# A change to a kernel

A Trainium2 kernel in Tile for eight cores. Each change is traced through the code before it is run; then its result is given, and at the end why.

## The inputs

From the reference program:

~~~python
D_MODEL = 1024
BATCH = 1
SEQ = 512
DEPTH = 2
LRU_WIDTH = D_MODEL // 2
LRU_BLOCKS = 8
LRU_BLOCK = LRU_WIDTH // LRU_BLOCKS
CONV_WIDTH = 4
LRU_C = 8.0
RET_HEADS = 8
RET_DIM = 64
RET_WIDTH = RET_HEADS * RET_DIM
RET_CHUNK = 128
RET_THETA = 10000.0
AB_IN = 2 * LRU_WIDTH + 4 * RET_WIDTH
AB_OUT = LRU_WIDTH + RET_WIDTH
NSA_HEADS = 16
NSA_KV_GROUPS = 4
NSA_HEAD_DIM = 64
NSA_REP = NSA_HEADS // NSA_KV_GROUPS
KV_WIDTH = NSA_KV_GROUPS * NSA_HEAD_DIM
CMP_LEN = 32
CMP_STRIDE = 16
SLC_LEN = 64
SLC_TOPK = 16
WINDOW = 512
NSA_QBLOCK = 32
ROPE_THETA = 500000.0
ROT_DIM = NSA_HEAD_DIM // 4
NSA_IN = NSA_HEADS * NSA_HEAD_DIM + 6 * KV_WIDTH + 3 * NSA_HEADS
FFN_HIDDEN = ((8 * D_MODEL // 3 + 255) // 256) * 256
EPS = 1e-6
NEG = -1e30
BIG = 1e30
N_EVEN = (DEPTH + 1) // 2
N_ODD = DEPTH // 2
kernel_name = 'hybrid_rglru_retention_nsa'
~~~

The reference program's inputs, by name, type and shape, before any split over the cores:

~~~text
x: bfloat16 [1, 512, 1024]
attn_norm: bfloat16 [2, 1024]
ab_w_in: bfloat16 [1, 1024, 3072]
conv_w: bfloat16 [1, 4, 512]
conv_b: bfloat16 [1, 512]
gate_a_w: bfloat16 [1, 8, 64, 64]
gate_a_b: bfloat16 [1, 512]
gate_x_w: bfloat16 [1, 8, 64, 64]
gate_x_b: bfloat16 [1, 512]
lru_lambda: bfloat16 [1, 512]
ab_w_out: bfloat16 [1, 1024, 1024]
nsa_w_in: bfloat16 [1, 1024, 2608]
cmp_pe_k: bfloat16 [1, 32, 64]
cmp_k_w1: bfloat16 [1, 2048, 64]
cmp_k_w2: bfloat16 [1, 64, 64]
cmp_pe_v: bfloat16 [1, 32, 64]
cmp_v_w1: bfloat16 [1, 2048, 64]
cmp_v_w2: bfloat16 [1, 64, 64]
nsa_w_out: bfloat16 [1, 1024, 1024]
ffn_norm: bfloat16 [2, 1024]
ffn_w1: bfloat16 [2, 1024, 2816]
ffn_w3: bfloat16 [2, 1024, 2816]
ffn_w2: bfloat16 [2, 2816, 1024]
final_norm: bfloat16 [1024]
~~~

## The kernel

This version passes the check below. Parts that the changes do not touch are left out, as marked.

~~~python
import math
import numpy as np
import ml_dtypes
import concourse.bass as bass
from concourse import mybir
BF = mybir.dt.bfloat16
F32 = mybir.dt.float32
AF = mybir.ActivationFunctionType
OP = mybir.AluOpType
AX = mybir.AxisListType
GROUP = [list(range(8))]
EPS = 1e-6
BIGNEG = -float(2.0 ** 100)
CORES = ("core_a", "core_b", "hbm")
def input_shard_spec():
    return {
        "x": (None, CORES, None),
        "conv_w": (None, None, CORES),
        "conv_b": (None, CORES),
        "gate_a_w": (None, CORES, None, None),
        "gate_a_b": (None, CORES),
        "gate_x_w": (None, CORES, None, None),
# ... lines 23 to 27 left out
def _bf(a):
    return np.ascontiguousarray(a).astype(ml_dtypes.bfloat16)
def _tables():
    t = {}
    t["ident"] = np.eye(128)
    k = np.arange(128)[:, None]
    q = np.arange(128)[None, :]
# ... lines 35 to 65 left out
    t["q31"] = np.repeat(q31, 2, 1)
    names = ["ident", "rcos", "rsin", "rperm", "ncos", "nsin", "nperm", "mask", "maskc", "q31"]
    cols, off = {}, 0
    for n in names:
        cols[n] = (off, t[n].shape[1])
        off += t[n].shape[1]
    big = np.concatenate([t[n] for n in names], 1)
    dec = np.zeros((8, 128, 512))
    for h in range(8):
        lg = math.log1p(-(2.0 ** (-5.0 - h)))
        d = np.arange(512)[None, :] - np.arange(128)[:, None]
        dec[h] = np.where(d >= 0, np.exp(np.maximum(d, 0) * lg), 0.0)
    return cols, _bf(big), _bf(dec.reshape(8 * 128, 512))
def kernel(tc, ins, outs):
    nc = tc.nc
    cols, big_np, dec_np = _tables()
    big_d = nc.inline_tensor(big_np, name="const_tables")
    dec_d = nc.inline_tensor(dec_np, name="const_decay")
    nbig = big_np.shape[1]
    out = outs[0]
    def gate(dma, after):
        tc.add_manual_dep(dma.ins, after.ins.name,
                          mybir.DependencyInfo(mybir.DependencyClass.Sync, mybir.DependencyReason.DATA),
                          reason="pace weight loads")
    from contextlib import ExitStack
    with ExitStack() as st:
        W = st.enter_context(tc.sbuf_pool(name="weights", bufs=1))
        T = st.enter_context(tc.sbuf_pool(name="work", bufs=1))
        T2 = st.enter_context(tc.sbuf_pool(name="work2", bufs=2))
        st.enter_context(tc.manual_schedule(engines={mybir.EngineType.Activation, mybir.EngineType.SP, mybir.EngineType.DVE}))
        pid = nc.sync.partition_id()
        xm = T.tile([64, 1024], BF, name="xm")
        nc.sync.dma_start(out=xm[:], in_=ins["x"][0])
        gain_r = W.tile([40, 128], BF, name="gain_r")
        nc.scalar.dma_start(out=gain_r[0:16], in_=ins["attn_norm"].rearrange("l (k p) -> (l k) p", p=128))
        big = W.tile([128, nbig], BF, name="big")
        nc.sync.dma_start(out=big[:, 0:128], in_=big_d[:, 0:128])
        nab = cols["rperm"][0] + 128
        def tab(n):
            o, w = cols[n]
            return big[:, o:o + w]
        ident = tab("ident")
        small = W.tile([128, 16], BF, name="small")
        nc.vector.memset(small[:], 0.0)
        gw = W.tile([128, 128], BF, name="gw")
        nc.vector.memset(gw[:], 0.0)
        nc.scalar.dma_start(out=small[64:128, 6:7], in_=ins["lru_lambda"].rearrange("o c -> c o"), allow_slow_non_contiguous=True)
        wab = W.tile([128, 8, 384], BF, name="wab")
        dec = W.tile([128, 512], BF, name="dec")
        pe_r = W.tile([32, 128], BF, name="pe_r")
        order = [1, 0, 2, 3, 5, 4]
        def load_wab(i):
            eng, p_ = nc.sync, pid
            return eng.dma_start(
                out=wab[:, :, i * 64:(i + 1) * 64],
                in_=ins["ab_w_in"][0, :, bass.ds(p_ * 64 + order[i] * 512, 64)].rearrange("(k p) c -> p k c", p=128))
# ... lines 122 to 129 left out
        def load_late():
            r = [nc.sync.dma_start(out=big[:, 128:nab], in_=big_d[:, 128:nab]), load_wab(5), load_wab(4)]
            r.append(nc.sync.dma_start(out=dec[:], in_=dec_d[bass.ds(pid * 128, 128), :]))
            nc.sync.dma_start(out=gain_r[16:32], in_=ins["ffn_norm"].rearrange("l (k p) -> (l k) p", p=128))
            nc.sync.dma_start(out=gain_r[32:40], in_=ins["final_norm"].rearrange("(k p) -> k p", p=128))
            nc.sync.dma_start(out=pe_r[:, 0:64], in_=ins["cmp_pe_k"][0])
            nc.sync.dma_start(out=pe_r[:, 64:128], in_=ins["cmp_pe_v"][0])
            return r
        ones = W.tile([128, 128], BF, name="ones")
        nc.vector.memset(ones[:], 1.0)
        avg = W.tile([128, 128], BF, name="avg")
        nc.vector.memset(avg[:], 1.0 / 1024)
        ones_f = W.tile([128, 1], F32, name="ones_f")
        nc.vector.memset(ones_f[:], 1.0)
        eps = W.tile([128, 1], F32, name="eps")
        nc.vector.memset(eps[:], EPS)
        avgf = W.tile([128, 1], F32, name="avgf")
        nc.vector.memset(avgf[:], 1.0 / 128)
        avg64 = W.tile([128, 128], BF, name="avg64")
        nc.vector.memset(avg64[:], 1.0 / 64)
        wos, w1, w3 = {}, {}, {}
        w2 = W.tile([128, 8, 3, 1024], BF, name="w2")
        w2s = [w2, w2]
        wn = W.tile([128, 8, 518], BF, name="wn")
        c1 = W.tile([128, 32, 128], BF, name="c1")
        c2k = W.tile([128, 128], BF, name="c2k")
        nc.vector.memset(c1[:], 0.0)
        nc.vector.memset(c2k[:], 0.0)
        c2v = W.tile([128, 64], BF, name="c2v")
        nc.vector.memset(c2v[:], 0.0)
        hid2 = W.tile([128, 8, 64], BF, name="hid2")
        nc.gpsimd.memset(hid2[:], 0.0)
        def load_wo():
            r = []
            wo = wos[0] = W.tile([128, 8, 1024], BF, tag="wo", name="wo")
            for q in range(4):
                for half in range(2):
                    r.append(nc.sync.dma_start(
                        out=wo[half * 64:half * 64 + 64, 2 * q:2 * q + 2],
                        in_=ins["ab_w_out"][0, half * 512 + q * 128:half * 512 + q * 128 + 128, :].rearrange("(r p) n -> p r n", p=64)))
            return r
        def load_w13(l):
            w1[l] = W.tile([128, 8, 352], BF, tag="w1", name="w1")
            w3[l] = W.tile([128, 8, 352], BF, tag="w3", name="w3")
            return [nc.sync.dma_start(out=w[l][:, 4 * h:4 * h + 4], in_=ins[n][l, 512 * h:512 * h + 512].rearrange("(k p) f -> p k f", p=128))
                    for h in range(2) for w, n in ((w1, "ffn_w1"), (w3, "ffn_w3"))]
        def load_w2(l, j, lo=0, hi=8):
            kk = 96 if j == 2 else 128
            return [nc.sync.dma_start(out=w2s[l][0:kk, c, j], in_=ins["ffn_w2"][l, c * 352 + j * 128:c * 352 + j * 128 + kk, :]) for c in range(lo, hi)]
        src_n = ins["nsa_w_in"][0]
        def re_n(a):
            return a.rearrange("(k p) c -> p k c", p=128)
        def load_wn(js):
            r = []
            g64 = (pid // 2) * 64
            for i, j in ((128, 2), (192, 4), (256, 0), (320, 1), (384, 3), (448, 5)):
                if i in js:
                    r.append(nc.sync.dma_start(out=wn[:, :, i:i + 64], in_=re_n(src_n[:, bass.ds(g64 + (1024 + j * 256), 64)])))
            return r
        def load_wq():
            return [nc.sync.dma_start(out=wn[:, :, 0:128], in_=re_n(src_n[:, bass.ds(pid * 128, 128)])),
                    nc.sync.dma_start(out=wn[:, :, 512:518], in_=re_n(src_n[:, bass.ds(pid * 6 + 2560, 6)]), allow_slow_non_contiguous=True)]
        ntr = cols["mask"][0]
        def load_ntab(i):
            a, b = ((nab, ntr), (ntr, nbig))[i]
            return [nc.sync.dma_start(out=big[:, a:b], in_=big_d[:, a:b])]
        def load_cmp():
            r = []
            for h in range(2):
                r.append(nc.sync.dma_start(out=c1[0:64, 16 * h:16 * h + 16, 0:64], in_=ins["cmp_k_w1"][0, 1024 * h:1024 * h + 1024].rearrange("(l d) e -> d l e", d=64)))
                r.append(nc.sync.dma_start(out=c1[64:128, 16 * h:16 * h + 16, 64:128], in_=ins["cmp_v_w1"][0, 1024 * h:1024 * h + 1024].rearrange("(l d) e -> d l e", d=64)))
            r.append(nc.sync.dma_start(out=c2k[0:64, 0:64], in_=ins["cmp_k_w2"][0]))
            r.append(nc.sync.dma_start(out=c2v[64:128, :], in_=ins["cmp_v_w2"][0]))
            return r
        def load_wno():
            wno = wos[1] = W.tile([128, 8, 1024], BF, tag="wo", name="wno")
            return [nc.sync.dma_start(out=wno[:, 2 * i:2 * i + 2], in_=ins["nsa_w_out"][0, 256 * i:256 * i + 256].rearrange("(r p) n -> p r n", p=128)) for i in range(4)]
        def paced(mm, load):
            for d in load():
                gate(d, mm)
        def prime(func):
            d = T2.tile([1, 1], F32, tag="prime", name="prime")
            nc.scalar.activation(d[:], ones_f[0:1], func)
        def load_wno():
            wno = wos[1] = W.tile([128, 8, 1024], BF, tag="wo", name="wno")
            return [nc.sync.dma_start(out=wno[:, 4 * i:4 * i + 4], in_=ins["nsa_w_out"][0, 512 * i:512 * i + 512].rearrange("(r p) n -> p r n", p=128)) for i in range(2)]
        qq = W.tile([128, 2, 512], BF, name="qq")
        kk = W.tile([128, 2, 512], BF, name="kk")
        kvc = W.tile([128, 512], BF, name="kvc")
        va = W.tile([128, 4, 2, 65], BF, name="va")
        kcp = W.tile([128, 128], BF, name="kcp")
        ge = W.tile([128, 128], BF, name="ge")
        vca = W.tile([128, 65], BF, name="vca")
        gt = W.tile([128, 4, 6], F32, name="gt")
        for t in (qq, kk):
            nc.gpsimd.memset(t[64:128], 0.0)
        pc = W.tile([128, 8, 128], BF, name="pc")
# ... lines 227 to 231 left out
        nc.gpsimd.memset(va[:], 1.0)
        hT = T.tile([128, 8, 64], F32, name="hT")
        gT = W.tile([128, 40], F32, name="gT")
        def bcast_t(ap):
            return ap.unsqueeze(2).to_broadcast([128, 8, 64])
        def bcast_k(ap):
            return ap.unsqueeze(1).to_broadcast([128, 8, 64])
        last = {}
        def warm(P, src, n):
            ps = P.tile([128, 512], F32, tag="m", bufs=4, name="warm")
            for i in range(n):
                nc.tensor.matmul(ps[:, 0:src.shape[-1]], ident, src, start=True, stop=True)
        def gather(P, gi, produce, late=None, early=None):
            hall = [T.tile([128, 2, 8, 64], BF, tag=f"hall{i}", bufs=2, name=f"hall{i}") for i in range(4)]
            rall = T.tile([128, 8, 64], F32, tag="rall", bufs=2, name="rall")
            rtall = T.tile([128, 8], F32, tag="rtall", bufs=2, name="rtall")
            dsts = hall + [rall] + ([rtall] if gi < 2 else [])
            with tc.collective(replica_groups=GROUP, shared_outs=[t[:] for t in dsts], sems=len(dsts)) as cc:
                ps = P.tile([128, 65], F32, tag="S", bufs=3, name="nrm")
                incs = []
                sqs = []
                def stat(q):
                    for k in range(2):
                        nc.tensor.matmul(ps[:, 0:64], avg[:], sqs[q][:, k], start=(q == 0 and k == 0), stop=(q == 3 and k == 1), skip_group_check=True)
                    if gi < 2:
                        for t in range(2):
                            for k in range(2):
                                nc.tensor.matmul(ps[t * 64:t * 64 + 64, 64:65], sqs[q][:, k], avg[:, 0:1], start=False, stop=(q == 3 and k == 1), skip_group_check=True)
                for q in range(4):
                    a, b = 2 * q, 2 * q + 2
                    O = produce(q)
                    if q:
                        stat(q - 1)
                    if gi == 0:
                        nc.vector.tensor_copy(hT[:, a:b], O)
                    else:
                        nc.vector.tensor_tensor(hT[:, a:b], hT[:, a:b], O, OP.add)
                    hb = T.tile([128, 2, 64], BF, tag=f"hb{q}", name=f"hb{q}")
                    nc.vector.tensor_tensor(hb[:], hT[:, a:b], gT[:, gi * 8 + a:gi * 8 + b].unsqueeze(2).to_broadcast([128, 2, 64]), OP.mult)
                    incs.append(cc.remote_dma_broadcast_einops(hall[q][:], hb[:], remote_sem=cc.sems[q], repeat="R p k f -> S p k R f"))
                    sq = T.tile([128, 2, 64], BF, tag=f"sq{q}", name=f"sq{q}")
                    nc.scalar.activation(sq[:], hT[:, a:b], AF.Square)
                    sqs.append(sq)
                cc.wait_inc(cc.sems[0], incs[0], acquire=[hall[0][:]])
                if early:
                    early(hall)
                stat(3)
                w = 65 if gi < 2 else 64
                std = T.tile([128, 65], F32, tag="std", name="std")
                nc.scalar.activation(std[:, 0:w], ps[:, 0:w], AF.Sqrt, bias=eps[:])
                rstd = T.tile([128, 65], F32, tag="rstd", name="rstd")
                rec = nc.vector.reciprocal(rstd[:, 0:w], std[:, 0:w])
                if late:
                    paced(rec, late)
                incs.append(cc.remote_dma_broadcast_einops(rall[:], rstd[:, 0:64], remote_sem=cc.sems[4], repeat="R p f -> S p R f"))
                if gi < 2:
                    incs.append(cc.remote_dma_broadcast_einops(rtall[:].unsqueeze(2), rstd[:, 64:65], remote_sem=cc.sems[5], repeat="R p f -> S p R f"))
                if gi == 0:
                    warm(P, hb[:].rearrange("p k t -> p (k t)"), 14)
                for i, t in list(enumerate(dsts))[1:]:
                    cc.wait_inc(cc.sems[i], incs[i], acquire=[t[:]])
            last["rt"] = rtall
            return hall, rall[:].rearrange("p a b -> p (a b)")
        def hk(hall, k):
            return hall[k // 2][:, k % 2]
        def tok_scale():
            rt = T.tile([128, 4], F32, tag="rt", bufs=2, name="rt")
            for i in range(2):
                nc.vector.tensor_copy(rt[i * 64:i * 64 + 64], last["rt"][i * 64:i * 64 + 64, i::2])
            return rt
        def alltoall(dst, src):
            with tc.collective(replica_groups=GROUP, shared_outs=[dst[:]], sems=1) as cc:
                (recv,) = cc.sems
                inc = cc.remote_dma_broadcast_einops(dst[:], src[:], remote_sem=recv, rearrange="R p S f -> S p R f")
                cc.wait_inc(recv, inc, acquire=[dst[:]])
        class Ffn:
            chunks = ((0, 128), (1, 128), (2, 96))
            def __init__(self, P, l):
                self.P, self.l, self.AB = P, l, {}
            def mms(self, hall, j, ks):
                if j not in self.AB:
                    self.AB[j] = [self.P.tile([128, 512], F32, tag="m", bufs=4, name=n) for n in "AB"]
                m = self.chunks[j][1]
                for ps, w in zip(self.AB[j], (w1[self.l], w3[self.l])):
                    for k in ks:
                        nc.tensor.matmul(ps[0:m, :], w[:, k, j * 128:j * 128 + m], hk(hall, k), start=(k == 0), stop=(k == 7))
            def early(self, hall):
                self.mms(hall, 0, range(2))
                self.mms(hall, 1, range(2))
        def ffn(P, f, hall, rall, pace={}):
            l = f.l
            prime(AF.Silu)
            hrs = [T.tile([128, 8, 64], BF, tag=f"hr{j}", bufs=2, name=f"hr{j}") for j in range(3)]
            with tc.collective(replica_groups=GROUP, shared_outs=[t[:] for t in hrs], sems=3) as cc:
                incs = []
                for j, m in f.chunks:
                    f.mms(hall, j, range(2, 8) if j < 2 else range(8))
                    A, B = f.AB[j]
                    s1 = T2.tile([128, 512], F32, tag="s1", name="s1")
                    nc.vector.tensor_tensor(s1[0:m], A[0:m, :], rall[0:m], OP.mult)
                    s2 = T2.tile([128, 512], F32, tag="silu", name="silu")
                    nc.scalar.activation(s2[0:m], s1[0:m], AF.Silu)
                    nc.vector.tensor_tensor(s2[0:m], s2[0:m], rall[0:m], OP.mult)
                    hid = hid2 if j == 2 else T.tile([128, 8, 64], BF, tag=f"hid{j}", name=f"hid{j}")
                    op = nc.vector.tensor_tensor(hid[0:m].rearrange("p s t -> p (s t)"), s2[0:m], B[0:m, :], OP.mult)
                    if ("hid", j) in pace:
                        paced(op, pace["hid", j])
                    incs.append(cc.remote_dma_broadcast_einops(hrs[j][:], hid[:], remote_sem=cc.sems[j], rearrange="R p S f -> S p R f"))
                prime(AF.Sqrt)
                for j in range(3):
                    cc.wait_inc(cc.sems[j], incs[j], acquire=[hrs[j][:]])
            O = [P.tile([128, 4, 64], F32, tag="S", bufs=3, name=f"O{i}") for i in range(2)]
            def mm2(j, kk, ms):
                for m in ms:
                    for c in range(8):
                        mm = nc.tensor.matmul(O[m // 4][:, m % 4], w2s[l][0:kk, c, j, m * 128:m * 128 + 128], hrs[j][0:kk, c],
                                              start=(j == 0 and c == 0 and m % 4 == 0), stop=(j == 2 and c == 7), skip_group_check=True)
            def produce(q):
                if q == 0:
                    mm2(0, 128, range(8))
                    mm2(1, 128, range(8))
                mm2(2, 96, range(2 * q, 2 * q + 2))
                return O[q // 2][:, 2 * q % 4:2 * q % 4 + 2]
            return produce
        def out_proj(P, recv, w, load=None):
            O = [P.tile([128, 4, 64], F32, tag="S", bufs=3, name=f"O{i}") for i in range(2)]
            def produce(q):
                for m in range(2 * q, 2 * q + 2):
                    for c in range(8):
                        nc.tensor.matmul(O[m // 4][:, m % 4], w[:, c, m * 128:m * 128 + 128], recv[:, c, :], start=(c == 0), stop=(c == 7))
                return O[q // 2][:, 2 * q % 4:2 * q % 4 + 2]
            return produce
        prime(AF.Sqrt)
        with tc.psum_pool(name="p0", bufs=1) as P:
            gp = P.tile([128, 40], BF, tag="m", bufs=4, name="gp")
            nc.tensor.transpose(gp[:, 0:16], gain_r[0:16], ident[0:16, 0:16])
            nc.vector.tensor_copy(gT[:, 0:16], gp[:, 0:16])
            def produce(q):
                xT = P.tile([128, 2, 64], BF, tag="m", bufs=4, name=f"xT{q}")
                for k in range(2):
                    nc.tensor.transpose(xT[:, k], xm[:, (2 * q + k) * 128:(2 * q + k) * 128 + 128], ident[0:64, 0:64])
                return xT[:]
            hall, rall = gather(P, 0, produce, lambda: load_late() + load_wo() + load_w13(0) + load_w2(0, 0, 0, 5))
        sm = W.tile([128, 12], F32, name="sm")
        lam = slice(64, 128)
        nlam, alam, e1, l1, sp, cneg, cpos = (sm[lam, i:i + 1] for i in range(7))
        hb = sm[:, 7:8]
        sf = W.tile([128, 16], F32, name="sf")
        nc.vector.tensor_copy(sf[:], small[:])
        nc.vector.tensor_scalar(hb, sf[:, 5:6], 0.5, None, OP.mult)
        nc.vector.tensor_scalar(nlam, small[lam, 6:7], -1.0, None, OP.mult)
        nc.vector.tensor_tensor(alam, nlam, small[lam, 6:7], OP.min)
# ... lines 384 to 387 left out
        dg = W.tile([128, 4, 128], BF, name="dg")
        for k in range(4):
            nc.gpsimd.tensor_scalar(dg[:, k], ident, sf[:, k:k + 1], None, OP.mult)
        abr = T.tile([128, 8, 64], BF, tag="rcv", name="rcv")
        with tc.psum_pool(name="pab", bufs=1) as P, tc.sbuf_pool(name="ab", bufs=1) as B:
            xyp = B.tile([128, 516], BF, name="xyp")
            nc.gpsimd.memset(xyp[:, 0:3], 0.0)
            xc = B.tile([128, 512], BF, name="xc")
            nc.gpsimd.memset(xc[:], 0.0)
            pA = P.tile([128, 512], F32, name="pA")
            pB = P.tile([128, 512], F32, name="pB")
            pC = P.tile([128, 512], F32, name="pC")
            pV = P.tile([128, 4, 64], F32, name="pV")
            def proj(i, ps, ks=range(8)):
                for k in ks:
                    nc.tensor.matmul(ps[:], wab[:, k, i * 128:i * 128 + 128], hk(hall, k), start=(k == 0), stop=(k == 7))
            sr = B.tile([128, 512], F32, name="sr")
            nc.gpsimd.tensor_tensor(sr[:], tab("rsin"), rall, OP.mult)
# ... lines 406 to 409 left out
            cr = B.tile([128, 512], F32, name="cr")
            nc.vector.tensor_tensor(cr[:], tab("rcos"), rall, OP.mult)
            wvm = W.tile([128, 8], F32, name="wvm")
            nc.vector.tensor_reduce(wvm[:], wab[:, :, 320:384], AX.X, OP.add)
            nc.vector.tensor_scalar(wvm[:], wvm[:], 1.0 / 64, None, OP.mult)
            wv = W.tile([128, 8, 64], BF, name="wv")
            nc.gpsimd.tensor_tensor(wv[:], wab[:, :, 320:384], wvm[:].unsqueeze(2).to_broadcast([128, 8, 64]), OP.subtract)
            proj(1, pB, range(2, 8))
            t1 = B.tile([128, 512], BF, name="t1")
            nc.vector.tensor_tensor(t1[:], pB[:], cr[:], OP.mult)
            t2 = B.tile([128, 512], BF, name="t2")
            nc.vector.tensor_tensor(t2[:], pB[:], sr[:], OP.mult)
            pD = P.tile([128, 512], F32, tag="s2", name="pD")
# ... lines 423 to 426 left out
            pG = P.tile([128, 512], F32, tag="s2", name="pG")
# ... lines 428 to 433 left out
            pR = P.tile([128, 512], F32, tag="s0", name="pR")
            nc.tensor.matmul(pR[:], ident, t1[:], start=True, stop=False)
            nc.tensor.matmul(pR[:], tab("rperm"), t2[:], start=False, stop=True)
            th = B.tile([128, 512], F32, name="th")
            nc.scalar.activation(th[:], pG[:], AF.Tanh, bias=hb, scale=0.5)
            qr = B.tile([64, 512], BF, name="qr")
            kr = B.tile([64, 512], BF, name="kr")
            gs = B.tile([64, 512], F32, name="gs")
# ... lines 442 to 444 left out
            tt = B.tile([128, 512], F32, name="tt")[64:128]
            nc.scalar.activation(tt[:], th[64:128], AF.Tanh, bias=cpos, scale=cpos)
            nc.vector.tensor_scalar(tt[:], tt[:], 0.0, None, OP.max)
            thg = B.tile([64, 512], F32, name="thg")
            nc.scalar.activation(thg[:], gs[:], AF.Tanh, scale=0.5)
            aa = B.tile([64, 512], F32, name="aa")
            nc.scalar.activation(aa[:], th[64:128], AF.Exp, bias=cneg, scale=cneg)
            prime(AF.Sqrt)
            n1 = B.tile([64, 512], F32, name="n1")
            nc.scalar.activation(n1[:], tt[:], AF.Sqrt, scale=0.25)
            ix = B.tile([64, 512], F32, name="ix")
            nc.gpsimd.tensor_scalar(ix[:], th[0:64], 1.0, None, OP.add)
            nc.gpsimd.tensor_tensor(ix[:], ix[:], xc[0:64], OP.mult)
            pO = P.tile([128, 4, 64], F32, name="pO")
            vb = B.tile([128, 4, 64], BF, name="vb")
            sds = []
            for J in range(4):
# ... lines 462 to 466 left out
                pS = P.tile([128, 512], F32, tag=f"s{(J + 1) % 3}", name="pS")
                nc.tensor.matmul(pS[:, 0:n], kr[:, J * 128:J * 128 + 128], qr[:, J * 128:512], start=True, stop=True)
                sd = B.tile([128, n], BF, name=f"sd{J}")
# ... lines 470 to 475 left out
            osq = B.tile([128, 4, 64], F32, name="osq")
# ... lines 477 to 481 left out
            gv = B.tile([128, 4], F32, name="gv")
# ... lines 483 to 485 left out
            gel = B.tile([64, 512], BF, name="gel")
# ... lines 487 to 490 left out
            on = B.tile([128, 4, 64], BF, name="on")
            nc.vector.tensor_tensor(on[:], pO[:], gv[:].unsqueeze(2).to_broadcast([128, 4, 64]), OP.mult)
            pT = P.tile([64, 512], BF, tag="s2", name="pT")
            for b in range(4):
                nc.tensor.transpose(pT[:, b * 128:b * 128 + 128], on[:, b], ident)
            pW = P.tile([128, 512], F32, tag="s1", name="pW")
            for i in range(10):
                nc.tensor.matmul(pW[:, 0:256], ident, on[:].rearrange("p a b -> p (a b)"), start=True, stop=True)
            hh = B.tile([64, 512], F32, name="hh")
            nc.vector.tensor_tensor_scan(hh[:], aa[:], ix[:], 0.0, OP.mult, OP.add)
            ab = B.tile([128, 8, 64], BF, name="ab")
            nc.vector.tensor_tensor(ab[64:128].rearrange("p a b -> p (a b)"), pT[:], sg[:], OP.mult)
            fin = nc.vector.tensor_tensor(ab[0:64].rearrange("p a b -> p (a b)"), hh[:], gel[:], OP.mult)
            paced(fin, lambda: load_w2(0, 0, 5, 8))
            alltoall(abr, ab)
            gp2 = P.tile([128, 40], BF, tag="s0", name="gp2")
            nc.tensor.transpose(gp2[:], gain_r[:], ident[0:40, 0:40])
            nc.vector.tensor_copy(gT[:, 16:40], gp2[:, 16:40])
        P = st.enter_context(tc.psum_pool(name="main", bufs=1))
        f0 = Ffn(P, 0)
        hall, rall = gather(P, 2, out_proj(P, abr, wos[0]), lambda: load_w2(0, 1) + load_w2(0, 2, 0, 2), f0.early)
# ... lines 512 to 515 left out
        def bank(n):
            return P.tile([128, 512], F32, tag="m", bufs=4, name=n)
        pnsa = {}
        def nproj(hall, n, ks):
            if n not in pnsa:
                pnsa[n] = bank(n)
            c = {"pQ": 0, "pK": 128, "pKV": 256}[n]
            for k in ks:
                nc.tensor.matmul(pnsa[n][:], wn[:, k, c:c + 128], hk(hall, k), start=(k == 0), stop=(k == 7))
        def nsa_early(hall):
            nproj(hall, "pQ", range(2))
            nproj(hall, "pK", range(2))
        hall, rall = gather(P, 1, prod, lambda: load_wn((256, 320)) + load_cmp() + load_wn((384, 448)) + load_ntab(1) + load_wno() + load_w13(1) + load_w2(1, 0) + load_w2(1, 1, 0, 4), nsa_early)
        prime(AF.Exp)
        orc = T.tile([128, 8, 64], BF, tag="rcv", name="rcv")
        with tc.sbuf_pool(name="nsa", bufs=1) as B:
            if True:
                cr = B.tile([128, 512], F32, name="ncr")
                nc.vector.tensor_tensor(cr[:], tab("ncos"), rall, OP.mult)
                sr = B.tile([128, 512], F32, name="nsr")
                nc.gpsimd.tensor_tensor(sr[:], tab("nsin"), rall, OP.mult)
                rt = tok_scale()
                rth = B.tile([128, 4], F32, name="rth")
                nc.vector.tensor_scalar(rth[:], rt[:], 0.5, None, OP.mult)
                pQ, pK = pnsa["pQ"], pnsa["pK"]
                def rot_mul(src):
                    a1 = B.tile([128, 512], BF, tag="a1", bufs=2, name="a1")
                    a2 = B.tile([128, 512], BF, tag="a2", bufs=2, name="a2")
                    nc.vector.tensor_tensor(a1[:], src[:], cr[:], OP.mult)
                    nc.vector.tensor_tensor(a2[:], src[:], sr[:], OP.mult)
                    return a1, a2
                def rot_add(a, dst, sc):
                    pp = P.tile([128, 512], F32, tag="S", bufs=3, name="rp")
                    nc.tensor.matmul(pp[:], ident, a[0][:], start=True, stop=False)
                    nc.tensor.matmul(pp[:], tab("nperm"), a[1][:], start=False, stop=True)
                    for h in range(2):
                        nc.scalar.activation(dst[0:64, h], pp[64 * h:64 * h + 64, :], AF.Copy, scale=sc)
                nproj(hall, "pQ", range(2, 8))
                aq = rot_mul(pQ)
                nproj(hall, "pK", range(2, 8))
                ak = rot_mul(pK)
                nproj(hall, "pKV", range(4))
                rot_add(aq, qq, 0.125)
                nproj(hall, "pKV", range(4, 6))
                rot_add(ak, kk, 1.0)
                nproj(hall, "pKV", range(6, 8))
                pKV, pCb = pnsa["pKV"], bank("pCb")
                nc.vector.tensor_tensor(kvc[:], pKV[:], rall, OP.mult)
                def values_in(b):
                    pv = P.tile([128, 134], F32, tag="S", bufs=3, name="pv")
                    for k in range(8):
                        nc.tensor.matmul(pv[:], hk(hall, k)[:, 2 * b:2 * b + 2, :].rearrange("p a t -> p (a t)"), wn[:, k, 384:518], start=(k == 0), stop=(k == 7))
                    nc.scalar.activation(va[:, b, :, 0:64], pv[:, 0:128].rearrange("p (a c) -> p a c", a=2), AF.Copy, scale=rt[:, b:b + 1])
                    nc.scalar.activation(gt[:, b], pv[:, 128:134], AF.Tanh, scale=rth[:, b:b + 1])
                    if b == 3:
                        nc.gpsimd.tensor_scalar(gt[:], gt[:], 0.5, 0.5, OP.mult, OP.add)
                        nc.gpsimd.tensor_tensor(gt[:, 0, 0:6:3], gt[:, 0, 0:6:3], tab("q31"), OP.mult)
                y, z, cb = (B.tile([128, w_], F32, name=n_) for n_, w_ in (("cy", 31), ("cz", 31), ("cb", 1)))
                k1, k2 = (B.tile([128, 31], BF, name=n_) for n_ in ("k1", "k2"))
                peT = B.tile([128, 32], BF, name="peT")
                pCm, pKc, pVc, pKp, pBias = (pCb[:, a_:b_] for a_, b_ in ((0, 31), (64, 95), (128, 192), (192, 223), (256, 257)))
                def cmp_a():
                    pT = P.tile([128, 32], BF, tag="S", bufs=3, name="pT")
                    nc.tensor.transpose(pT[:], pe_r[:], ident[0:32, 0:32])
                    nc.vector.tensor_copy(peT[:], pT[:])
                    for l in range(32):
                        nc.tensor.matmul(pCm, c1[:, l], kvc[:, l:l + 481:16], start=(l == 0), stop=(l == 31))
                    for l in range(32):
                        nc.tensor.matmul(pBias, c1[:, l], peT[:, l:l + 1], start=(l == 0), stop=(l == 31))
                def cmp_b():
                    nc.vector.tensor_copy(cb[:], pBias)
                    nc.scalar.activation(y[:], pCm, AF.Identity, bias=cb[:])
                    nc.gpsimd.tensor_tensor(z[:], y[:], y[:], OP.mult)
                    nc.gpsimd.tensor_scalar(z[:], z[:], 0.044715, 1.0, OP.mult, OP.add)
                    nc.gpsimd.tensor_tensor(z[:], z[:], y[:], OP.mult)
                    nc.gpsimd.tensor_scalar(y[:], y[:], 0.5, None, OP.mult)
                def cmp_c():
                    nc.scalar.activation(z[:], z[:], AF.Tanh, scale=math.sqrt(2.0 / math.pi))
                    nc.gpsimd.tensor_scalar(z[:], z[:], 1.0, None, OP.add)
                    nc.gpsimd.tensor_tensor(ge[:, 0:31], z[:], y[:], OP.mult)
                def cmp_m():
                    nc.tensor.matmul(pKc, c2k[:], ge[:, 0:31], start=True, stop=True)
                    nc.tensor.matmul(pVc, ge[:], c2v[:], start=True, stop=True)
                def cmp_d():
                    nc.vector.tensor_tensor(k1[:], pKc, tab("ncos")[:, 31:512:16], OP.mult)
                    nc.vector.tensor_tensor(k2[:], pKc, tab("nsin")[:, 31:512:16], OP.mult)
                    nc.vector.tensor_copy(vca[:, 0:64], pVc)
                def cmp_n():
                    nc.tensor.matmul(pKp, ident, k1[:], start=True, stop=False)
                    nc.tensor.matmul(pKp, tab("nperm"), k2[:], start=False, stop=True)
                def cmp_e():
                    nc.vector.tensor_copy(kcp[:, 0:31], pKp)
                nmc = B.tile([128, 8], F32, name="nmc")
                ec = B.tile([128, 8, 31], F32, name="ec")
                ptc = B.tile([128, 8, 128], BF, name="ptc")
                cs = {}
                def cat_a():
                    pSc = cs["S"] = P.tile([128, 8, 31], F32, tag="S", bufs=3, name="pSc")
                    for h in range(2):
                        for I in range(4):
                            i = h * 4 + I
                            nc.tensor.matmul(pSc[:, i], qq[:, h, I * 128:I * 128 + 128], kcp[:, 0:31], start=True, stop=False)
                            nc.tensor.matmul(pSc[:, i], ident, tab("maskc")[:, I * 31:I * 31 + 31], start=False, stop=True)
                    nc.vector.tensor_reduce(nmc[:], pSc[:], AX.X, OP.max, negate=True)
                    nc.vector.tensor_tensor(ec[:], pSc[:], nmc[:].unsqueeze(2).to_broadcast([128, 8, 31]), OP.add)
                    nc.scalar.activation(pc[:, :, 0:31], ec[:], AF.Exp)
                def cat_b():
                    pTc = P.tile([128, 8, 128], BF, tag="S", bufs=3, name="pTc")
                    for i in range(8):
                        nc.tensor.transpose(pTc[:, i], pc[:, i], ident)
                    nc.scalar.activation(ptc[:, 0:4], pTc[:, 0:4], AF.Copy)
                    nc.vector.tensor_copy(ptc[:, 4:8], pTc[:, 4:8])
                def cat_c():
                    for h in range(2):
                        for I in range(4):
                            nc.tensor.matmul(acc_at(I, h * 3), ptc[:, h * 4 + I], vca[:], start=True, stop=True)
                acc = [None] * 4
                def acc_at(I, i):
                    if acc[I] is None:
                        acc[I] = bank(f"acc{I}")
                    return acc[I][:, i * 65:i * 65 + 65]
                turned = P.tile([128, 2, 4, 128], BF, name="turned")
                ps_, pts = {}, {}
                base = (0, 1, 3, 6)
                def score(u, I):
                    h, br = u // 2, u % 2
                    n = (I + 1) * 128
                    pS = P.tile([128, 512], F32, tag="S", bufs=3, name="pSx")
                    nc.tensor.matmul(pS[:, 0:n], qq[:, h, I * 128:I * 128 + 128], kk[:, br, 0:n], start=True, stop=False)
                    nc.tensor.matmul(pS[:, n - 128:n], ident, tab("mask"), start=False, stop=True)
                    nm = B.tile([128, 1], F32, tag="nm", bufs=8, name="nm")
                    nc.vector.tensor_reduce(nm[:], pS[:, 0:n], AX.X, OP.max, negate=True)
                    pb = ps_[u, I] = B.tile([128, n], BF, tag=f"pb{I}", bufs=2, name=f"pb{I}")
                    nc.scalar.activation(pb[:], pS[:, 0:n], AF.Exp, bias=nm[:])
                def turn(u, g):
                    if u not in pts:
                        pts[u] = B.tile([128, 10, 128], BF, tag="pt", bufs=3, name="pt")
                    blocks = [(I, J) for I in ((0, 1), (2,), (3,))[g] for J in range(I + 1)]
                    pt = turned[:, (3 * u + g) % 2]
                    for i, (I, J) in enumerate(blocks):
                        nc.tensor.transpose(pt[:, i], ps_[u, I][:, J * 128:J * 128 + 128], ident)
                    n, o = len(blocks), base[blocks[0][0]]
                    if g < 2:
                        nc.vector.tensor_copy(pts[u][:, o:o + n], pt[:, 0:n])
                    else:
                        nc.scalar.activation(pts[u][:, o:o + n], pt[:, 0:n], AF.Copy)
                def value(u, I):
                    h, br = u // 2, u % 2
                    for J in range(I + 1):
                        nc.tensor.matmul(acc_at(I, h * 3 + 1 + br), pts[u][:, base[I] + J], va[:, J, br], start=(J == 0), stop=(J == I))
                plan = {}
                def at(step, f, *args):
                    plan.setdefault(step, []).append(lambda: f(*args))
                for u in range(4):
                    for I in range(4):
                        at(4 * u + I, score, u, I)
                    for g, d in ((0, 4), (1, 5), (2, 6)):
                        at(4 * u + d, turn, u, g)
                    for I, d in ((0, 6), (1, 6), (2, 7), (3, 8)):
                        at(13 if (u, I) == (0, 3) else 4 * u + d, value, u, I)
                for b in range(4):
                    at(b, values_in, b)
                for i, f in ((2, cmp_a), (4, cmp_b), (6, cmp_c), (8, cmp_m), (9, cmp_d), (11, cmp_n), (12, cmp_e), (13, cat_a), (16, cat_b), (17, cat_c)):
                    at(i, f)
                for step in sorted(plan):
                    for f in plan[step]:
                        f()
                oT = B.tile([128, 8, 64], BF, name="oT")
                for I in range(4):
                    rl = B.tile([128, 6], F32, tag="rl", bufs=2, name="rl")
                    nc.vector.reciprocal(rl[:], acc[I][:, 64:64 + 65 * 6:65])
                    nc.vector.tensor_tensor(rl[:], rl[:], gt[:, I], OP.mult)
                    ot = B.tile([128, 3, 2, 64], BF, tag="ot", bufs=2, name="ot")
                    nc.vector.tensor_tensor(ot[:].rearrange("p b h d -> p h b d"),
                                            acc[I][:, 0:390].rearrange("p (h b d) -> p h b d", h=2, b=3)[:, :, :, 0:64],
                                            rl[:].rearrange("p (h b) -> p h b", h=2).unsqueeze(3).to_broadcast([128, 2, 3, 64]), OP.mult)
                    pOT = P.tile([128, 128], F32, tag="S", bufs=3, name="pOT")
                    for b in range(3):
                        nc.tensor.matmul(pOT[:], ot[:, b].rearrange("p h d -> p (h d)"), ident, start=(b == 0), stop=(b == 2))
                    if I < 3:
                        for b in range(3):
                            nc.tensor.transpose(turned[:, I % 2, b], ot[:, b].rearrange("p h d -> p (h d)"), ident)
                    nc.scalar.activation(oT[:, 2 * I:2 * I + 2].rearrange("p a b -> p (a b)"), pOT[:], AF.Copy)
                prime(AF.Sqrt)
                alltoall(orc, oT)
        f1 = Ffn(P, 1)
        hall, rall = gather(P, 3, out_proj(P, orc, wos[1]), lambda: load_w2(1, 1, 4, 8) + load_w2(1, 2), f1.early)
        if True:
            prod = ffn(P, f1, hall, rall)
            pF = P.tile([128, 4, 128], BF, tag="m", bufs=4, name="pF")
            sqs, hgs = [], []
            Os = [prod(q) for q in range(4)]
            ps = P.tile([128, 1], F32, tag="S", bufs=3, name="nrm")
            for q in range(4):
                a, b = 2 * q, 2 * q + 2
                nc.vector.tensor_tensor(hT[:, a:b], hT[:, a:b], Os[q], OP.add)
                sq = T.tile([128, 2, 64], BF, tag=f"sq{q}", name=f"sq{q}")
                nc.scalar.activation(sq[:], hT[:, a:b], AF.Square)
                hg = T.tile([128, 2, 64], BF, tag=f"hb{q}", name=f"hb{q}")
                nc.gpsimd.tensor_tensor(hg[:], hT[:, a:b], gT[:, 32 + a:32 + b].unsqueeze(2).to_broadcast([128, 2, 64]), OP.mult)
                hf = q // 2
                for t in range(2):
                    for k in range(2):
                        nc.tensor.matmul(ps[t * 64:t * 64 + 64], sq[:, k], avg[:, 0:1], start=(q == 0 and k == 0), stop=(q == 3 and k == 1), skip_group_check=True)
                for k in range(2):
                    nc.tensor.transpose(pF[hf * 64:hf * 64 + 64, 2 * (q % 2) + k], hg[:, k], ident)
            rstd = T.tile([128, 1], F32, name="rstdf")
            nc.scalar.activation(rstd[:], ps[:], AF.Sqrt, bias=eps[:])
            nc.vector.reciprocal(rstd[:], rstd[:])
            ofs = [T.tile([128, 256], BF, name=f"of{i}") for i in range(2)]
            oalls = [T.tile([128, 8, 256], BF, name=f"oall{i}") for i in range(2)]
# ... lines 727 to 733 left out
            for i in range(2):
                for hf in range(2):
                    eng = nc.sync if hf == 0 else nc.scalar
                    eng.dma_start(out=out[0, :, hf * 512 + i * 256:hf * 512 + i * 256 + 256].rearrange("(r t) c -> t r c", t=64),
                                  in_=oalls[i][hf * 64:hf * 64 + 64])
~~~

## The check

Each version is built for the chip and then run in the instruction-level simulator with its race detector on. The run must end, and the outputs must be finite and agree with the reference within bounds. A version can fail by a data race, a semaphore race, a deadlock, NaN or inf, wrong values, a read of memory that it has not written, or a refusal by the build. The simulator fills memory that was never written with NaN and refuses most reads of bytes that still belong to an earlier tile. Tile gives a tile its slot at its first write; tiles of one tag take their slots in the order in which the code first writes them, while other ready work may be reordered; a deadlock over slots is found when the kernel is built.

## Change 1, to the kernel above

~~~diff
--- before.py
+++ after.py
@@ -92,7 +92,7 @@
         W = st.enter_context(tc.sbuf_pool(name="weights", bufs=1))
         T = st.enter_context(tc.sbuf_pool(name="work", bufs=1))
         T2 = st.enter_context(tc.sbuf_pool(name="work2", bufs=2))
-        st.enter_context(tc.manual_schedule(engines={mybir.EngineType.Activation, mybir.EngineType.SP, mybir.EngineType.DVE}))
+        st.enter_context(tc.manual_schedule(engines={mybir.EngineType.Activation, mybir.EngineType.SP, mybir.EngineType.DVE, mybir.EngineType.PE}))
         pid = nc.sync.partition_id()
         xm = T.tile([64, 1024], BF, name="xm")
         nc.sync.dma_start(out=xm[:], in_=ins["x"][0])
@@ -240,17 +240,21 @@
         def warm(P, src, n):
             ps = P.tile([128, 512], F32, tag="m", bufs=4, name="warm")
             for i in range(n):
-                nc.tensor.matmul(ps[:, 0:src.shape[-1]], ident, src, start=True, stop=True)
+                mm = nc.tensor.matmul(ps[:, 0:src.shape[-1]], ident, src, start=True, stop=True)
+            return mm
         def gather(P, gi, produce, late=None, early=None):
             hall = [T.tile([128, 2, 8, 64], BF, tag=f"hall{i}", bufs=2, name=f"hall{i}") for i in range(4)]
             rall = T.tile([128, 8, 64], F32, tag="rall", bufs=2, name="rall")
             rtall = T.tile([128, 8], F32, tag="rtall", bufs=2, name="rtall")
             dsts = hall + [rall] + ([rtall] if gi < 2 else [])
             with tc.collective(replica_groups=GROUP, shared_outs=[t[:] for t in dsts], sems=len(dsts)) as cc:
-                ps = P.tile([128, 65], F32, tag="S", bufs=3, name="nrm")
+                ps = None
                 incs = []
                 sqs = []
                 def stat(q):
+                    nonlocal ps
+                    if q == 0:
+                        ps = P.tile([128, 65], F32, tag="S", bufs=3, name="nrm")
                     for k in range(2):
                         nc.tensor.matmul(ps[:, 0:64], avg[:], sqs[q][:, k], start=(q == 0 and k == 0), stop=(q == 3 and k == 1), skip_group_check=True)
                     if gi < 2:
@@ -281,13 +285,13 @@
                 nc.scalar.activation(std[:, 0:w], ps[:, 0:w], AF.Sqrt, bias=eps[:])
                 rstd = T.tile([128, 65], F32, tag="rstd", name="rstd")
                 rec = nc.vector.reciprocal(rstd[:, 0:w], std[:, 0:w])
-                if late:
+                if late and gi:
                     paced(rec, late)
                 incs.append(cc.remote_dma_broadcast_einops(rall[:], rstd[:, 0:64], remote_sem=cc.sems[4], repeat="R p f -> S p R f"))
                 if gi < 2:
                     incs.append(cc.remote_dma_broadcast_einops(rtall[:].unsqueeze(2), rstd[:, 64:65], remote_sem=cc.sems[5], repeat="R p f -> S p R f"))
                 if gi == 0:
-                    warm(P, hb[:].rearrange("p k t -> p (k t)"), 14)
+                    paced(warm(P, hb[:].rearrange("p k t -> p (k t)"), 14), late)
                 for i, t in list(enumerate(dsts))[1:]:
                     cc.wait_inc(cc.sems[i], incs[i], acquire=[t[:]])
             last["rt"] = rtall
@@ -340,26 +344,29 @@
                 prime(AF.Sqrt)
                 for j in range(3):
                     cc.wait_inc(cc.sems[j], incs[j], acquire=[hrs[j][:]])
-            O = [P.tile([128, 4, 64], F32, tag="S", bufs=3, name=f"O{i}") for i in range(2)]
+            O = quarters(P)
             def mm2(j, kk, ms):
                 for m in ms:
                     for c in range(8):
-                        mm = nc.tensor.matmul(O[m // 4][:, m % 4], w2s[l][0:kk, c, j, m * 128:m * 128 + 128], hrs[j][0:kk, c],
-                                              start=(j == 0 and c == 0 and m % 4 == 0), stop=(j == 2 and c == 7), skip_group_check=True)
+                        mm = nc.tensor.matmul(O[m // 2][:, m % 2], w2s[l][0:kk, c, j, m * 128:m * 128 + 128], hrs[j][0:kk, c],
+                                              start=(j == 0 and c == 0 and m % 2 == 0), stop=(j == 2 and c == 7), skip_group_check=True)
             def produce(q):
                 if q == 0:
                     mm2(0, 128, range(8))
                     mm2(1, 128, range(8))
                 mm2(2, 96, range(2 * q, 2 * q + 2))
-                return O[q // 2][:, 2 * q % 4:2 * q % 4 + 2]
+                return O[q][:]
             return produce
+        def quarters(P):
+            return [P.tile([128, 2, 64], F32, tag="S", bufs=3, name=f"O{i}") for i in range(3)] + [
+                P.tile([128, 2, 64], F32, tag="turned", bufs=1, name="O3")]
         def out_proj(P, recv, w, load=None):
-            O = [P.tile([128, 4, 64], F32, tag="S", bufs=3, name=f"O{i}") for i in range(2)]
+            O = quarters(P)
             def produce(q):
                 for m in range(2 * q, 2 * q + 2):
                     for c in range(8):
-                        nc.tensor.matmul(O[m // 4][:, m % 4], w[:, c, m * 128:m * 128 + 128], recv[:, c, :], start=(c == 0), stop=(c == 7))
-                return O[q // 2][:, 2 * q % 4:2 * q % 4 + 2]
+                        nc.tensor.matmul(O[m // 2][:, m % 2], w[:, c, m * 128:m * 128 + 128], recv[:, c, :], start=(c == 0), stop=(c == 7))
+                return O[q][:]
             return produce
         prime(AF.Sqrt)
         with tc.psum_pool(name="p0", bufs=1) as P:
@@ -554,9 +561,9 @@
                 aq = rot_mul(pQ)
                 nproj(hall, "pK", range(2, 8))
                 ak = rot_mul(pK)
-                nproj(hall, "pKV", range(4))
+                nproj(hall, "pKV", range(2))
                 rot_add(aq, qq, 0.125)
-                nproj(hall, "pKV", range(4, 6))
+                nproj(hall, "pKV", range(2, 6))
                 rot_add(ak, kk, 1.0)
                 nproj(hall, "pKV", range(6, 8))
                 pKV, pCb = pnsa["pKV"], bank("pCb")
@@ -634,7 +641,7 @@
                     if acc[I] is None:
                         acc[I] = bank(f"acc{I}")
                     return acc[I][:, i * 65:i * 65 + 65]
-                turned = P.tile([128, 2, 4, 128], BF, name="turned")
+                turned = P.tile([128, 2, 4, 128], BF, tag="turned", bufs=1, name="turned")
                 ps_, pts = {}, {}
                 base = (0, 1, 3, 6)
                 def score(u, I):
@@ -692,9 +699,9 @@
                     pOT = P.tile([128, 128], F32, tag="S", bufs=3, name="pOT")
                     for b in range(3):
                         nc.tensor.matmul(pOT[:], ot[:, b].rearrange("p h d -> p (h d)"), ident, start=(b == 0), stop=(b == 2))
-                    if I < 3:
-                        for b in range(3):
-                            nc.tensor.transpose(turned[:, I % 2, b], ot[:, b].rearrange("p h d -> p (h d)"), ident)
+                    pW = P.tile([128, 384], F32, tag="S", bufs=3, name="pW")
+                    for i in range(3):
+                        nc.tensor.matmul(pW[:], ident, ot[:].rearrange("p b h d -> p (b h d)"), start=True, stop=True)
                     nc.scalar.activation(oT[:, 2 * I:2 * I + 2].rearrange("p a b -> p (a b)"), pOT[:], AF.Copy)
                 prime(AF.Sqrt)
                 alltoall(orc, oT)
@@ -705,10 +712,11 @@
             pF = P.tile([128, 4, 128], BF, tag="m", bufs=4, name="pF")
             sqs, hgs = [], []
             Os = [prod(q) for q in range(4)]
-            ps = P.tile([128, 1], F32, tag="S", bufs=3, name="nrm")
             for q in range(4):
                 a, b = 2 * q, 2 * q + 2
                 nc.vector.tensor_tensor(hT[:, a:b], hT[:, a:b], Os[q], OP.add)
+                if q == 0:
+                    ps = P.tile([128, 1], F32, tag="S", bufs=3, name="nrm")
                 sq = T.tile([128, 2, 64], BF, tag=f"sq{q}", name=f"sq{q}")
                 nc.scalar.activation(sq[:], hT[:, a:b], AF.Square)
                 hg = T.tile([128, 2, 64], BF, tag=f"hb{q}", name=f"hb{q}")
~~~

### Trace

1. Hunks in order.
 - `manual_schedule(engines=...)` gains `PE`: matmuls and transposes now issue in written order, as Activation, SP and DVE already did.
 - `warm` returns its last matmul.
 - In `gather`, `ps` (tag "S", 3 slots) is made inside `stat(0)`.
 - At gi 0 the late loads are gated on the last warm matmul, not on `rec`.
 - `ffn` and `out_proj` take `quarters(P)`: O0 to O2 in "S", O3 in "turned", each [128, 2, 64].
 - `nproj` of pKV is split 2/4/2 instead of 4/2/2.
 - `turned` gets an explicit tag and `bufs=1`.
 - The tail transposes into `turned` become three matmuls into `pW` (tag "S").
 - The final `ps` is made after the first `hT` add.

2. PSUM space in pool "main". Tag "m" has 4 slots, "S" has 3, "turned" has 1. The widest tiles are [128, 512] F32 = 2048 bytes and `turned` 2·4·128·2 = 2048 bytes, one bank each. That makes 8 banks of 8. O3 is 512 bytes and shares the "turned" slot. The space closes exactly.

3. Names. `quarters` is defined after `ffn` in the text but before the first call of either user, and it is a local of `kernel`, so the closure finds it. `nonlocal ps` binds the `ps = None` in `gather`, which precedes `def stat`. `stat(0)` runs at q = 1, before `stat(1)` and before the `std` read of `ps`. These names are sound.

4. Does the new order of "S" first writes block PE in `out_proj`? PE writes O0 (q=0), O1 (q=1), then `ps` in `stat(0)`, then O2 (q=2). O2 is the fourth and needs O0 free. O0's last reader is the q=0 `hT` add, traced before `produce(2)`. O3 goes to "turned". No later instruction is needed to free the slot.

5. In `ffn`, `produce(0)` writes O0, O1, O2 and O3 at once through `mm2(0, 128, range(8))`. `ps` then needs O0's slot. The q=0 add reads O0 after `mm2(2, 96, range(0, 2))`, which precedes `stat(0)` on PE. At the end of the kernel, all four `prod(q)` calls come first, then the q=0 add, then the matmuls into `ps`. Both are ordered forwards.

6. Accumulation bits. In `mm2`, `start` is set at j=0, c=0, m%2=0, thus once per bank: m=0, 2, 4, 6. For m=1 the bits of columns 64 to 127 were cleared by m=0's first matmul, so its first one overwrites and later ones add. The Trainium skill's PSUM page states that clearing covers the whole 2 KiB bank. In `out_proj` each m runs its eight c values to the end before the next m starts, so a clear harms no open group. Values are right: O[m//2][:, m%2], read as `O[q][:]`, is blocks 2q and 2q+1.

7. Gate at gi 0. The warm tile is the sixth "m" tile of p0 (gp, xT0..xT3, warm), taking xT0's slot, long read by DVE. The warm matmuls read `hb` of q=3, written earlier. The gated loads follow on SP. The printed waits give no return edge from these loads to warm.

8. Tail `pW`: [128, 384] F32 is 1536 bytes, one bank. `ident` is [128,128], `ot` is 3·2·64 = 384 columns of BF. Nothing reads `pW`, so it frees after its matmuls. pOT and pW alternate over 3 slots, and the Activation copy of pOT is traced before the next pOT. This stands.

9. pKV split: k = 0,1 then 2..5 then 6,7, so eight trips with start at 0 and stop at 7. pKV's "m" slot is freed by the earlier FFN reads. The sums are unchanged.

10. PE in written order also affects the `plan` loop, whose text was not altered. The "m" tiles there are first written as pQ, pK, pKV, pCb, acc0, acc1, acc2, acc3, with 4 slots. acc0 and acc1 come at step 6 from `value(0,0)` and `value(0,1)` and replace pQ and pK, both read earlier by `rot_mul`. acc2 comes at step 7 from `value(0,2)` and replaces pKV, read by `kvc`. Which instruction first writes acc3, and is pCb free by then?

11. `value(0,3)` is placed at 13 by `at(13 if (u, I) == (0, 3) else 4 * u + d, value, u, I)`. But u=1, I=3, d=8 gives step 4+8 = 12. So `value(1,3)` at step 12 calls `acc_at(3, 2)`, finds `acc[3] is None` and opens the bank. acc0, acc1 and acc2 are all live until the final `rl`/`ot` reads, so acc3 can only take pCb's slot.

12. pCb's last reader is `cmp_e`: `nc.vector.tensor_copy(kcp[:, 0:31], pKp)`, with pKp = pCb[:, 192:223]. It is also at step 12. Insertion order within step 12 is: u=1 gives `value(1,3)`; u=2 gives `turn(2,0)` (8+4); u=3 gives `score(3,0)`; the final loop gives `cmp_e`. `values_in` uses steps 0 to 3 only. So the written order is value(1,3), turn(2,0), score(3,0), cmp_e.

13. Could DVE run `cmp_e` ahead? DVE is in the manual set, so it issues after the DVE work of `turn(2,0)`, where g = 0 takes `nc.vector.tensor_copy(pts[u][:, o:o + n], pt[:, 0:n])`, and after `score(3,0)`'s `tensor_reduce`. That copy needs three transposes on PE, (0,0), (1,0) and (1,1), written after `value(1,3)`. The reduce needs score matmuls that also lie behind it.

14. The circle, with PE manual: PE stands at the first matmul of `value(1,3)`, waiting for pCb's release; the release needs `cmp_e`; `cmp_e` stands behind the `turn(2,0)` copy on DVE; that copy needs transposes behind `value(1,3)` on PE. Before the change PE was not manual, so the ready transposes and scores could pass the blocked matmul, which broke the circle. Now nothing does.

15. Is another release possible? pCb is one tile: pCm, pKc, pVc, pKp and pBias are slices of it, so no part frees earlier. `cmp_n`, which writes pKp, is at step 11, before the block, so the data is ready but its reader cannot issue. The circle has no way out.

16. Places not visible include the pab part with lines left out, and lines 512 to 515. The finding does not rest on them, because the four "m" slots at step 12 are fixed by printed lines.

17. Weighing. The reworked O tiles, `ps`, the gate and `pW` all close in steps 3 to 9. The slot circle at plan step 12 is certain on every schedule that keeps PE and DVE in written order, and a deadlock over slots is met when the kernel is built, before any value is computed. The forecast is a deadlock found by the build.

Verdict before the run: it deadlocks (chance of passing: 5 in 100).

### Result

The version deadlocked.

~~~text
concourse.bass_interp.DeadlockException: Deadlock detected!
Tile acc3_1383 (needed by I-1384, InstMatmult from kernel.py::672) is waiting for a slot of tag 'm' of pool 'main' (bufs=4); all of that tag's slots are held by acc0_1302, acc1_1304, acc2_1317, pCb_1115.
If the tiles on a line above must be live at the same time, raise bufs= for their tag or give some of them another tag.
Core 0, ins I-1385, InstMatmult from kernel.py::672 deadlocked waiting for instruction I-1384, InstMatmult from kernel.py::672 to start in instruction I-1385
Core 0, ins I-1386, InstMatmult from kernel.py::672 deadlocked waiting for instruction I-1385, InstMatmult from kernel.py::672 to start in instruction I-1386
Core 0, ins I-1389, InstMatmult from kernel.py::663 deadlocked waiting for instruction I-1387, InstMatmult from kernel.py::672 to start in instruction I-1389
Core 0, ins I-1390, InstMatmult from kernel.py::663 deadlocked waiting for instruction I-1389, InstMatmult from kernel.py::663 to start in instruction I-1390
Core 0, ins I-1391, InstMatmult from kernel.py::663 deadlocked waiting for instruction I-1389, InstMatmult from kernel.py::663 to start in instruction I-1391
Core 0, ins I-1392, InstTensorCopy from kernel.py::666 deadlocked waiting for instruction I-1391, InstMatmult from kernel.py::663 to complete in instruction I-1392
Core 0, ins I-1392, InstTensorCopy from kernel.py::666 deadlocked waiting for instruction I-1389, InstMatmult from kernel.py::663 to complete in instruction I-1392
Core 0, ins I-1392, InstTensorCopy from kernel.py::666 deadlocked waiting for instruction I-1390, InstMatmult from /
~~~

## Trying a fix

Steps 11 to 14 found this fault: `acc3_1383` is the bank that `value(1, 3)` opens, I-1384 its first matmul, and `pCb_1115` the only holder that can be released. I-1389 to I-1391 are the transposes of `turn(2, 0)`, I-1392 its copy. `acc3` must open after `cmp_e`.

~~~diff
--- before.py
+++ after.py
@@ -680,5 +680,5 @@
                         at(4 * u + d, turn, u, g)
                     for I, d in ((0, 6), (1, 6), (2, 7), (3, 8)):
-                        at(13 if (u, I) == (0, 3) else 4 * u + d, value, u, I)
+                        at(13 if (u, I) in ((0, 3), (1, 3)) else 4 * u + d, value, u, I)
                 for b in range(4):
                     at(b, values_in, b)
~~~

At step 13 `value(0, 3)` opens `acc3`. Its wait is for `cmp_e`, whose DVE predecessors need only PE work of steps up to 12. `pts[1]` lives one step longer, but `pts[3]` takes the slot of `pts[0]` at step 16, after step 13. No space is added. PE order from here on was never reached by the build; the later "S", "turned" and "m" tiles all follow their predecessors' readers. The left-out tail lines remain a small risk. Chance of passing: 88 in 100.

The patched version passed the check.

The run confirms that opening `acc3` at step 13 lets the build finish and the whole check pass; the patched version was not run on a chip. The patch cures the fault and keeps every hunk of change 1. It gives up the place of `value(1, 3)` at step 12, ahead of `turn(2, 0)` and `score(3, 0)`. Moving `cmp_e` to step 11, written after `cmp_n`, is another place to mend, untested.

## Why change 1 failed

The rule comes from the code and the message: a first write on an engine kept in written order must not wait for a slot whose release itself depends on work queued behind that write. The same plan lines stand in the kernel before change 1, which passed. There PE was outside the manual set, so ready transposes and scores could pass the blocked matmul and let DVE reach `cmp_e`.

On a chip. The build stops while the instructions are being ordered, so no program exists and nothing reaches a chip.

The trace in hindsight. The forecast was right, and its cause is the real one. Steps 10 to 14 decided it, and they hold. Step 16 names some of the omitted parts and rests nothing on them.

The patched version keeps every hunk of change 1 and alters one line that change 1 had left as it was. For the check, its result agrees with what steps 2 to 9 closed: the eight banks, the quarter tiles, the moved `ps`, the gate on the warm matmuls and `pW`. No run tested these hunks one by one. The trace named no second fault, and the run showed none.

To carry over. When an engine is added to a manual schedule, list for each full tag the holder that must be released for the next first write. Check that neither the uses that must end before its release, nor anything queued ahead of them on an engine in written order, depends on work queued behind that first write. A release that is only written later does no harm if it depends on none of that work.
